# A change to a kernel

A Trainium2 kernel in raw Bass. Each change is traced through the code before it is run; then its result is given, and at the end why.

## The inputs

From the reference program:

~~~python
D_MODEL = 1024
BATCH = 1
SEQ = 256
DEPTH = 1
RET_HEADS = 4
RET_DK = 128
RET_DV = 256
RET_CHUNK = 128
ROPE_BASE = 10000.0
ATT_PATTERNS = ((128, 1), (512, 4), (2048, 16))
ATT_GROUPS = 3
ATT_HEADS_PER_GROUP = 4
ATT_HEADS = ATT_GROUPS * ATT_HEADS_PER_GROUP
ATT_DH = 128
ATT_QBLOCK = 128
REL_BUCKETS = 32
REL_MAX_EXACT = REL_BUCKETS // 2
REL_MAX_DIST = 2048
N_EXPERTS = 32
TOP_K = 4
D_EXPERT = D_MODEL
SWIGLU_LIMIT = 7.0
SWIGLU_ALPHA = 1.702
MOE_BLOCK = 128
EPS = 1e-6
GN_EPS = 1e-5
RET_QK_W = RET_HEADS * RET_DK
RET_V_W = RET_HEADS * RET_DV
ATT_W = ATT_HEADS * ATT_DH
ATT_OUT_W = ATT_HEADS_PER_GROUP * ATT_DH
IN_SPLITS = (RET_QK_W, RET_QK_W, RET_V_W, RET_V_W, ATT_W, ATT_W, ATT_W, D_MODEL, D_MODEL)
IN_W = 9728
DEPTH_2 = 2
N_MIXERS = 2
HEAD_DIM = 64
N_MIX_HEADS = 12
W_MIX = N_MIX_HEADS * HEAD_DIM
N_MEM_HEADS = 4
W_MEM = N_MEM_HEADS * HEAD_DIM
N_MEM = 256
GMLP_CHUNK = 128
MOBA_BLOCK = 256
MOBA_TOPK = 3
MOBA_Q_BLOCK = 64
LN_EPS = 1e-5
def setup_inputs(seed=0):
    out = dict(first_inputs(seed))
    for name, value in second_inputs(seed + 1).items():
        if name != "x":
            out[name + "_2"] = value
    return out
def setup_inputs(seed=0):
    import zlib
    import numpy as np
    out = dict(_drawn_inputs(seed))
    spreads = {}
    factors = {'g_mix': 4.208,
     'rel_bias': 5.609,
     'g_ffn': 3.565,
     'b_router': 5.51,
     'b_mlp1': 8.0,
     'b_mlp2': 45.157,
     'g_final': 2.715,
     'a_ln_v_g_2': 89.906,
     'a_ln_v_b_2': 91.574,
     'a_b_s_2': 8.948,
     'mem_2': 2.758,
     'w_mem_kv_2': 2.694}
    for name, (base, spread) in spreads.items():
        noise = np.random.default_rng([zlib.crc32(name.encode()), seed]).standard_normal(out[name].shape)
        drawn = base * np.exp(spread * noise) if base else spread * noise
        out[name] = __import__('jax').numpy.asarray(drawn.astype(out[name].dtype))
    for name, factor in factors.items():
        out[name] = (out[name] * factor).astype(out[name].dtype)
    return out
~~~

## The kernel

This version passes the check below. Parts that the changes do not touch are left out, as marked.

~~~python
import math
from contextlib import ExitStack
import numpy as np
import concourse.bass as bass
from concourse import mybir
FP32 = mybir.dt.float32
F32R = mybir.dt.float32r
I32 = mybir.dt.int32
ALU = mybir.AluOpType
ACT = mybir.ActivationFunctionType
AX = mybir.AxisListType
P = 128
S = 256
T = S // P
D = 1024
KC = D // P
N = 512
IN_W = 9728
RH, RDK, RDV = 4, 128, 256
PATTERNS = ((128, 1), (512, 4), (2048, 16))
AG, AH, ADH = 3, 4, 128
BUCKETS, MAX_EXACT, MAX_DIST = 32, 16, 2048
E = 32
CAP = 64
ROUNDS = S // CAP
LIMIT, SWISH = 7.0, 1.702
EPS, GN_EPS, LN_EPS = 1e-6, 1e-5, 1e-5
NEG = -1.0e30
HEADS, DH = 12, 64
W_MIX, W_MEM, M_HEADS, N_MEM = HEADS * DH, 256, 4, 256
# ... lines 31 to 33 left out
ALPHA = (2.0 * DEPTH_2) ** 0.25
SLOT = 2048
RING = 12
BANKS = 8
WIDE = 256
UNIT = SLOT // 2
BUFFERS = 4
TAB = 384
TABLES = {
# ... lines 43 to 46 left out
AT, TABLE_W = {}, {}
# ... lines 48 to 53 left out
def bucket_of(dist):
    ratio = np.log(np.maximum(dist, 1).astype(np.float32) / np.float32(MAX_EXACT)) / np.float32(math.log(MAX_DIST / MAX_EXACT))
    large = np.minimum(MAX_EXACT + (ratio * np.float32(BUCKETS - MAX_EXACT)).astype(np.int32), BUCKETS - 1)
    return np.where(dist < MAX_EXACT, dist, large)
def shape_constants():
    tables = {name: np.zeros((P, w), np.float32) for name, w in TABLE_W.items()}
    def put(name, value):
        table, a, w = AT[name]
        tables[table][:, a:a + w] = np.asarray(value, np.float32).reshape(P, w)
# ... lines 63 to 90 left out
class Job:
    def __init__(self, name, by, slots, units):
        self.name, self.by, self.slots, self.units = name, by, slots, units
        self.index = self.bank = self.freed = self.before = self.hi = None
        self.apart = False
class Jobs:
    def __init__(self, banks):
        self.banks, self.turn = list(banks), 0
        self.list, self.by_name, self.counts, self.last_in = [], {}, {"act": 0, "dve": 0}, {}
        self.jobs = self.highs = self.parts = self.taken = 0
        self.slots, self.units, self.released, self.raw_released = [], [], {}, {}
        self.takes = {}
    def _slot(self, kind, src):
# ... lines 104 to 114 left out
        return q
    def rows(self, w, col, n=N):
        per = SLOT // n
        total = w.shape[0] // P
        return [self._slot("rows", w[P * k:P * min(k + per, total), col:col + n].rearrange("(k p) n -> p k n", p=P)) for k in range(0, total, per)]
    def wide(self, w, col):
        return [self._slot("wide", w[:, col:col + WIDE].rearrange("(k p) n -> p k n", p=P))]
    def raw(self, src):
        return [self._slot("raw", src)]
    def add(self, name, by, slots=(), bank=None, high=False):
        job = Job(name, by, list(slots), [u for q in slots for u in self.slots[q][2]])
        job.index = self.jobs
        self.jobs += 1
        if bank is None:
            bank = self.banks[self.turn % len(self.banks)]
            self.turn += 1
        job.bank, job.before = bank, self.last_in.get(bank)
        self.last_in[bank] = job
        self.counts[by] += 1
        job.freed = self.counts[by]
        if high:
            self.highs += 1
            job.hi = self.highs
        self.list.append(job)
        self.by_name[name] = job
        self._release(job)
        return job
    def pair(self, name, by, slots, apart=False):
        for t in range(T):
            self.add(f"{name}t{t}", by, slots).apart = apart
    def piece(self, name, by, slots):
        job = Job(name, by, list(slots), [])
        self.list.append(job)
        if by == "pe":
            self.parts += 1
            self.raw_released[slots[-1]] = ("part", self.parts)
            return
        self.takes.setdefault(len(self.units) - 1, []).append(job)
        self.taken += 1
        job.freed = self.taken
        self.raw_released[slots[-1]] = ("taken", self.taken)
# ... lines 156 to 169 left out
    def full(self, name):
        return self.by_name[name].index + 1
# ... lines 172 to 174 left out
        def split(u):
            yield "split", u
            for job in self.takes.get(u, ()):
                yield "take", job
# ... lines 179 to 205 left out
class Stream:
    def __init__(self, nc, sem, jobs, ring, ring_slots, high, low):
        self.nc, self.jobs, self.ring, self.ring_slots, self.high, self.low = nc, jobs, ring, ring_slots, high, low
        self.full, self.part, self.taken = sem("full"), sem("part_done"), sem("slot_taken")
        self.freed = {"act": sem("freed_by_act"), "dve": sem("freed_by_dve")}
        self.slot_here = [sem(f"slot_here{k}") for k in range(ring_slots)]
        self.hi_ready, self.lo_ready = sem("hi_ready"), sem("lo_ready")
    def wait_tensor(self, eng, release):
        which, n = release
        eng.wait_ge({"full": self.full, "part": self.part, "taken": self.taken}[which], n)
    def wait_freed(self, eng, name):
        job = self.jobs.by_name[name]
        eng.wait_ge(self.freed[job.by], job.freed)
    def wait_here(self, eng, q):
        eng.wait_ge(self.slot_here[q % self.ring_slots], 16 * (q // self.ring_slots + 1))
    def load(self, sp, q):
        kind, src, _ = self.jobs.slots[q]
        if q >= self.ring_slots:
            old = q - self.ring_slots
            if self.jobs.slots[old][0] == "raw":
                self.wait_tensor(sp, self.jobs.raw_released[old])
            else:
                sp.wait_ge(self.lo_ready, self.jobs.slots[old][2][-1] + 1)
        k, n = src.shape[1], src.shape[2]
        at = (q % self.ring_slots) * SLOT
        sp.dma_start(self.ring[:, at:at + k * n].rearrange("p (k n) -> p k n", n=n), src).then_inc(self.slot_here[q % self.ring_slots], 16)
    def views(self, u):
        q, part, chunks, n = self.jobs.units[u]
        at = (q % self.ring_slots) * SLOT
        if self.jobs.slots[q][0] == "wide":
            raw = self.ring[:, at:at + SLOT].rearrange("p (k n) -> p k n", k=KC)[:, :, P * part:P * part + P]
            return raw, *(b[:, u % BUFFERS, :].rearrange("p (k n) -> p k n", k=KC) for b in (self.high, self.low))
        raw = self.ring[:, at + UNIT * part:at + UNIT * part + chunks * n]
        return raw, self.high[:, u % BUFFERS, 0:chunks * n], self.low[:, u % BUFFERS, 0:chunks * n]
    def split_high(self, act, u):
        raw, hi, _ = self.views(u)
        self.wait_here(act, self.jobs.units[u][0])
        if u >= BUFFERS:
            self.wait_tensor(act, self.jobs.released[u - BUFFERS])
        self.nc.scalar.copy(hi, raw).then_inc(self.hi_ready, 1)
    def split_low(self, dve, u):
        raw, hi, lo = self.views(u)
        dve.wait_ge(self.hi_ready, u + 1)
        self.nc.vector.tensor_tensor(lo, raw, hi.bitcast(FP32), ALU.subtract).then_inc(self.lo_ready, 1)
    def start(self, pe, job):
        if job.before is not None:
            pe.wait_ge(self.freed[job.before.by], job.before.freed)
    def natural(self, pe, jobs, outs, xh, xl, ready=None):
        units = jobs[0].units
        total = sum(self.jobs.units[u][2] for u in units)
        shared = len(units) - BUFFERS if jobs[0].apart else len(units)
        passes = [(u, range(T), True) for u in units[:shared]]
        for t in range(T):
            passes += [(u, (t,), t == T - 1) for u in units[shared:]]
        per = self.jobs.units[units[0]][2]
        for u, tiles, final in passes:
            _, _, chunks, n = self.jobs.units[u]
            pe.wait_ge(self.lo_ready, u + 1)
            if ready is not None:
                ready(u - units[0])
            k = per * (u - units[0])
            for c in range(chunks):
                hi, lo = (b[:, u % BUFFERS, n * c:n * c + n] for b in (self.high, self.low))
                for t in tiles:
                    s = slice(P * t, P * t + P)
# ... lines 271 to 275 left out
                k += 1
            if final and u != units[-1]:
                last.then_inc(self.part, 1)
    def transposed(self, pe, job, bank, xh, xl):
        for a, u in enumerate(job.units):
            pe.wait_ge(self.lo_ready, u + 1)
            for k in range(KC):
                out = bank[:, S * a:S * a + S]
                hi, lo = (b[:, u % BUFFERS, P * k:P * k + P] for b in (self.high, self.low))
                self.nc.tensor.matmul(out, hi, xh[:, k, :], start=k == 0, stop=False)
                self.nc.tensor.matmul(out, hi, xl[:, k, :], start=False, stop=False)
                last = self.nc.tensor.matmul(out, lo, xh[:, k, :], start=False, stop=k == KC - 1)
            last.then_inc(self.full if u == job.units[-1] else self.part, 1)
class Chain:
    def __init__(self, eng, sem):
        self.eng, self.sem, self.n = eng, sem, 0
    def __call__(self, ins):
        self.n += 1
        ins.then_inc(self.sem, 1)
        self.eng.wait_ge(self.sem, self.n)
    def mark(self, ins):
        self.n += 1
        ins.then_inc(self.sem, 1)
    def sync(self):
        self.eng.wait_ge(self.sem, self.n)
def free(tile, at, *shape):
    w = int(np.prod(shape))
    v = tile[:, at:at + w]
    if len(shape) == 1:
        return v
    names = "abcd"[:len(shape)]
    return v.rearrange("p (%s) -> p %s" % (" ".join(names), " ".join(names)), **{n: s for n, s in zip(names[1:], shape[1:])})
def const(M, name, *shape):
    table, a, w = AT[name]
    return free(M[table], a, *(shape or (w,)))
def mixer(nc, M, A, scratch):
    x_sb, bank, small = M["x"], M["bank"], M["small"]
    ctx = ExitStack()
    RING_MIX = 4
    base = M["base"]
    arena = ctx.enter_context(nc.sbuf_tensor("mixer_arena", [P, 18944], FP32))
    M = dict(M, mixer=ctx.enter_context(nc.sbuf_tensor("mixer_consts", [P, TABLE_W["mixer"]], FP32)))
    ring = ctx.enter_context(nc.sbuf_tensor("mixer_ring", [P, RING_MIX * SLOT], FP32))
    high = ctx.enter_context(nc.sbuf_tensor("mixer_w_hi", [P, BUFFERS, UNIT], F32R))
    low = ctx.enter_context(nc.sbuf_tensor("mixer_w_lo", [P, BUFFERS, UNIT], F32R))
    xh = ctx.enter_context(nc.sbuf_tensor("mixer_x_hi", [P, 2 * KC, S], F32R))
    xl = ctx.enter_context(nc.sbuf_tensor("mixer_x_lo", [P, 2 * KC, S], F32R))
# ... lines 323 to 345 left out
    mod4 = ctx.enter_context(nc.sbuf_tensor("mixer_mod", [P, 4, D // 4], FP32))[:, :, :]
# ... lines 347 to 355 left out
    jobs = Jobs(range(BANKS - 1))
    w_in = A["w_in"][0]
    ada_last = {}
    def ada_piece(g, j, by="dve"):
        if by == "dve":
            ada_last[g] = jobs.taken + 1
        jobs.piece(f"ada{g}.{j}", by, jobs.raw(A["w_ada"][0, 2 * P * j:2 * P * (j + 1), D * g:D * (g + 1)].rearrange("(k p) n -> p k n", p=P)))
    ada_left = [(g, j) for g in range(2, 6) for j in range(4)]
    def some_ada():
        if ada_left:
            g, j = ada_left.pop(0)
            ada_piece(g, j)
            if j == 3:
                jobs.add(f"ada{g}", "dve", bank=BANKS - 1)
# ... lines 370 to 375 left out
    for g in (1, 0):
        for j in range(4):
            ada_piece(g, j, "pe" if j == 1 + g else "dve")
    for name in ("col1", "col0a", "col0b"):
        jobs.add(name, "dve")
    def column(g, k):
        job = jobs.by_name["col1" if g else "col0a" if k < 4 else "col0b"]
        n = k if g else k % 4
        return job, bank[job.bank][:, n:n + 1]
    for name, col in (("rq", 0), ("rk", 512), ("rv0", 1024), ("rv1", 1536)):
        jobs.pair(name, "dve" if name in ("rq", "rk") else "act", jobs.rows(w_in, col))
        some_ada()
    for n in range(2):
        for t in range(T):
            jobs.add(f"rT{n}{t}", "act")
    for n in range(2):
        jobs.pair(f"rg{n}", "act", jobs.rows(w_in, 2048 + N * n))
        some_ada()
    units = [(h, t) for h in range(RH) for t in range(T)]
    fill = []
    for u in range(len(units) + 1):
        fill.append(([f"rs{u}"] if u < len(units) else []) + ([f"ry{u - 1}"] if u else []))
    fill += [[], []]
    for what, col in (("aq", 3072), ("ak", 4608)):
        for n in range(AG * AH // 2):
            jobs.add(f"{what}{n}", "act", jobs.wide(w_in, col + WIDE * n))
            for name in (fill.pop(0) if fill else []):
                jobs.add(name, "dve")
            if n % 2:
                some_ada()
    for g in range(AG - 1):
        jobs.pair(f"av{g}", "act", jobs.rows(w_in, 6144 + N * g))
        if g == 0:
            for n in range(4):
                jobs.add(f"retT{n}", "dve", high=True)
        some_ada()
    filler = [(f"av{AG - 1}", "act", w_in, 6144 + N * (AG - 1))]
    filler += [(f"{what}{half}", by, w, col + N * half)
              for what, by, w, col in (("ro", "act", A["w_ret_o"][0], 0), ("ga", "act", w_in, 7680), ("gb", "act", w_in, 8704)) for half in range(2)]
    for u in range(len(units) + 1):
        if u:
            for n in range(1 + units[u - 1][1]):
                jobs.add(f"pT{u - 1}{n}", "act")
        if u < len(units):
            jobs.add(f"sa{u}", "act")
            jobs.add(f"sb{u}", "act")
        if u > 1:
            jobs.add(f"ao{u - 1}", "dve", high=True)
        if filler:
            for _ in range(2 if u == 1 else 1):
                name, by, w, col = filler.pop(0)
                jobs.pair(name, by, jobs.rows(w, col))
            if u == 1:
                jobs.add("ao0", "dve", high=True)
        elif u == len(units) - 1:
            for n in range(8):
                jobs.add(f"mod{2 + n // 4}.{n % 4}", "act")
        some_ada()
    assert not filler and not ada_left
    for half in range(2):
        jobs.pair(f"to{half}", "dve", jobs.rows(A["w_att_o"][0], N * half))
    for n in range(8):
        jobs.add(f"mod{4 + n // 4}.{n % 4}", "act" if n // 4 else "dve")
    for t in range(T):
        for half in range(2):
            jobs.add(f"mT{t}{half}", "dve", high=True)
    for half in range(2):
        jobs.pair(f"wo{half}", "dve", jobs.rows(A["w_o"][0], N * half))
    with ctx:
        def sem(name):
            return ctx.enter_context(nc.semaphore("mix_" + name))
        stream = Stream(nc, sem, jobs, ring, RING_MIX, high, low)
        full, freed_by_act, freed_by_dve = stream.full, stream.freed["act"], stream.freed["dve"]
        wait_freed, xh_ready, ga_applied = stream.wait_freed, sem("xh_ready"), sem("ga_applied")
        const_here, table_here, x_here, tiny_here, rel_here = sem("const_here"), sem("table_here"), sem("x_here"), sem("tiny_here"), sem("rel_here")
        columns_ready, hx_high, hx_low, scale_ready, h_value = sem("columns_ready"), sem("hx_high"), sem("hx_low"), sem("scale_ready"), sem("h_value")
        ffn_row_here = sem("ffn_row_here")
        rel_ready, table_out, bias_here = sem("rel_ready"), sem("table_out"), sem("bias_here")
        dve_step, act_step = sem("dve_step"), sem("act_step")
        squares_ready, mean_ready, root_ready = sem("squares_ready"), sem("mean_ready"), sem("root_ready")
        h_ready, rot_ready = sem("h_ready"), sem("rot_ready")
        var_ready, ret_root_ready, ret_ready = sem("var_ready"), sem("ret_root_ready"), sem("ret_ready")
        max_ready, probs_ready, merged_ready, x_ready = sem("max_ready"), sem("probs_ready"), sem("merged_ready"), sem("x_ready")
        block = ctx.enter_context(nc.Block())
        def high_places(job, b, parts=None):
            parts = xh if parts is None else parts
            name = job.name
            if name.startswith("ao"):
                h, t = units[int(name[2:])]
                return parts[:, KC + h, P * t:P * t + P], b[:, 0:P]
            t, half = (int(name[4]) // 2, int(name[4]) % 2) if name.startswith("retT") else (int(name[2]), int(name[3]))
            at = 4 * half + (KC if name.startswith("retT") else 0)
            return parts[:, at:at + 4, P * t:P * t + P], b.rearrange("p (k s) -> p k s", k=4)
        @block.sync
        def _(sp):
            sp.dma_start(rows16[0:KC, :], A["c"][0].rearrange("(k p) -> k p", p=P)).then_inc(tiny_here, 16)
            sp.dma_start(rows16[KC:2 * KC, :], A["g_mix"][0].rearrange("(k p) -> k p", p=P)).then_inc(tiny_here, 16)
            sp.dma_start(rows16[2 * KC:4 * KC, :], A["b_ada"][0, 0:2 * D].rearrange("(k p) -> k p", p=P)).then_inc(tiny_here, 16)
            sp.dma_start(M["common"][:, :], A["table_common"]).then_inc(const_here, 16)
            sp.dma_start(x_sb[:, :, :], A["x"][0].rearrange("(t p) d -> p t d", p=P)).then_inc(x_here, 16)
            for q in range(len(jobs.slots)):
                stream.load(sp, q)
                if q == 8:
                    sp.dma_start(M["mixer"][:, :], A["table_mixer"]).then_inc(table_here, 16)
                    sp.dma_start(M["b12"][:, :], A["b_ada"][0].rearrange("(k n) -> k n", n=N)).then_inc(table_here, 16)
# ... lines 481 to 496 left out
        def _(act):
            chain = Chain(act, act_step)
            def rms_roots(src):
                for t in range(T):
                    nc.scalar.activation(hnat[:, t, :], src[:, t, :], ACT.Square, accum_out=sumsq[:, t:t + 1]).then_inc(squares_ready, 1)
                act.wait_ge(mean_ready, 1)
                nc.scalar.activation(rstd, rstd, ACT.Sqrt).then_inc(root_ready, 1)
            for what, job in jobs.sequence():
# ... lines 505 to 511 left out
                if job.hi:
# ... lines 513 to 515 left out
                    continue
                if job.by != "act":
                    if name in ("col0a", "col0b"):
                        act.wait_ge(freed_by_act, jobs.by_name["nT11"].freed)
# ... lines 520 to 583 left out
        def _(dve):
# ... lines 585 to 597 left out
            decay = const(M, "decay", 2, RH, P)
            def divide(u):
                w = P * (units[u][1] + 1)
                wait_freed(dve, f"sb{u}")
                step(nc.vector.tensor_tensor(rsum[:, u % 2:u % 2 + 1], lsum[:, u % 2, 0:1], lsum[:, u % 2, 1:2], ALU.add))
                step(nc.vector.reciprocal(rsum[:, u % 2:u % 2 + 1], rsum[:, u % 2:u % 2 + 1]))
                pr = probs[:, u % 2, :, 0:w]
                nc.vector.tensor_scalar(pr, pr, rsum[:, u % 2:u % 2 + 1], None, ALU.mult).then_inc(probs_ready, 1)
            def take(job):
                g, j = int(job.name[3]), int(job.name[5])
                at = (job.slots[0] % RING_MIX) * SLOT
                stream.wait_here(dve, job.slots[0])
                for k in range(2):
                    rows, c = ring[:, at + D * k:at + D * k + D], cs[:, 2 * j + k:2 * j + k + 1]
                    if j + k == 0:
                        if g > 2:
                            dve.wait_ge(full, jobs.full(f"ada{g - 1}"))
                        step(nc.vector.tensor_scalar(ada_sums[g], rows, c, None, ALU.mult))
                        continue
                    if k == 0:
                        dve.wait_ge(stream.taken, job.freed - 1)
                    ins = nc.vector.scalar_tensor_tensor(ada_sums[g], rows, c, ada_sums[g], ALU.mult, ALU.add)
                    if k == 0:
                        step(ins)
                    else:
                        ins.then_inc(stream.taken, 1)
            for what, job in jobs.sequence():
                if what == "split":
                    stream.split_low(dve, job)
                    continue
                if what == "take":
                    take(job)
                    continue
                name = job.name
                b = bank[job.bank]
                if job.hi:
                    dve.wait_ge(full, job.index + 1)
                    dve.wait_ge(xh_ready, job.hi)
                    dst, src = high_places(job, b, xl)
                    nc.vector.tensor_tensor(dst, src, high_places(job, b)[0].bitcast(FP32), ALU.subtract).then_inc(freed_by_dve, 1)
                    if name[:2] == "ao" and 1 < int(name[2:]) + 1 < len(units):
                        divide(int(name[2:]) + 1)
                    continue
                if job.by != "dve":
                    if name[:2] == "ga":
                        half, t = int(name[2]), int(name[4])
                        cols = slice(N * half, N * half + N)
                        wait_freed(dve, f"ro{half}t{t}")
                        wait_freed(dve, name)
                        nc.vector.tensor_tensor(m1[:, t, cols], m1[:, t, cols], sig[:, t, cols], ALU.mult).then_inc(ga_applied, 1)
                    if name[:2] == "sb":
                        u = int(name[2:])
                        w = P * (units[u][1] + 1)
                        ba = bank[jobs.by_name[f"sa{u}"].bank].rearrange("p (g k) -> p g k", k=S)[:, :, 0:w]
                        dve.wait_ge(full, jobs.full(name))
                        step.mark(nc.vector.tensor_reduce(mx2[:, u % 2, 0:1], ba, AX.XY, ALU.max))
                        step(nc.vector.tensor_reduce(mx2[:, u % 2, 1:2], b[:, 0:w], AX.X, ALU.max))
                        nc.vector.tensor_reduce(negmax[:, u % 2:u % 2 + 1], mx2[:, u % 2, :], AX.X, ALU.max, negate=True).then_inc(max_ready, 1)
                        if u < 2:
                            divide(u)
                    continue
                if name.startswith("ada"):
                    dve.wait_ge(full, job.index + 1)
                    nc.vector.tensor_copy(mod4[:, int(name[3:]) - 2, :], b[:, 0:D // 4]).then_inc(freed_by_dve, 1)
                    continue
                if name == "col1":
                    dve.wait_ge(full, job.index + 1)
                    step.sync()
                    nc.vector.tensor_tensor(scale_1, b[:, 0:KC], scale_1, ALU.add).then_inc(freed_by_dve, 1)
                    dve.wait_ge(freed_by_dve, job.freed)
                    nc.vector.tensor_tensor(scale, scale_1, g_col, ALU.mult).then_inc(scale_ready, 1)
                    continue
                if name in ("col0a", "col0b"):
                    dve.wait_ge(full, job.index + 1)
                    part = range(4) if name == "col0a" else range(4, KC)
                    nc.vector.tensor_tensor(shift[:, part[0]:part[0] + 4], b[:, 0:4], shift_b[:, part[0]:part[0] + 4], ALU.add).then_inc(freed_by_dve, 1)
                    dve.wait_ge(scale_ready, 1)
                    dve.wait_ge(freed_by_dve, job.freed)
                    wait_freed(dve, "nT11")
                    for k in [*part, None]:
                        if k is not None:
                            nc.vector.tensor_scalar(hT[:, k, :], nT[:, k, :], scale[:, k:k + 1], shift[:, k:k + 1], ALU.mult, ALU.add).then_inc(h_value, 1)
                        low = part[-1] if k is None else k - 1
                        if low >= part[0]:
                            dve.wait_ge(h_value, low + 1)
                            dve.wait_ge(hx_high, low + 1)
                            nc.vector.tensor_tensor(xl[:, low, :], hT[:, low, :], xh[:, low, :].bitcast(FP32), ALU.subtract).then_inc(hx_low, 1)
                    continue
                if name.startswith("mod"):
                    cols = slice(D // 4 * int(name[5]), D // 4 * (int(name[5]) + 1))
                    dve.wait_ge(full, job.index + 1)
                    dve.wait_ge(ffn_row_here, 16)
                    nc.vector.scalar_tensor_tensor(rows_mod[:, 2, cols], b[:, 0:D // 4], 1.0, g_ffn_row[:, cols], ALU.add, ALU.mult).then_inc(freed_by_dve, 1)
                    continue
                if name[:2] in ("rq", "rk"):
                    i, t = "qk".index(name[1]), int(name[3])
                    dve.wait_ge(full, job.index + 1)
                    if T * i + t:
                        dve.wait_ge(rot_ready, T * i + t)
# ... lines 697 to 758 left out
        def _(pe):
# ... lines 760 to 762 left out
            def bias_of(b, n, width):
                pick = ident[0:12, n:n + 1].to_broadcast([12, width])
                return nc.tensor.matmul(b, pick, b12[:, :], start=False, stop=True)
            for job in jobs.list:
                name = job.name
                if job.index is None:
                    if job.by == "pe":
                        g, j = int(name[3]), int(name[5])
                        stream.wait_here(pe, job.slots[0])
                        at = (job.slots[0] % RING_MIX) * SLOT
                        wait_freed(pe, "cT")
                        for k in range(KC):
                            col, out = column(g, k)
                            first = k in ((0,) if g else (0, 4))
                            if first:
                                stream.start(pe, col)
                            for a in range(2):
                                last = nc.tensor.matmul(out, ring[:, at + D * a + P * k:at + D * a + P * k + P], cs[:, 2 * j + a:2 * j + a + 1], start=first and a == 0, stop=False)
                        last.then_inc(stream.part, 1)
                    continue
                b = bank[job.bank]
                if len(job.units) and name[-2:] == "t1":
                    continue
                stream.start(pe, job)
                if name == "cT":
                    last = nc.tensor.transpose(b[:, 0:4 * KC], rows16[:, :], ident[0:4 * KC, 0:4 * KC])
                elif name.startswith("tab"):
                    g = int(name[3:])
                    if g == 0:
                        pe.wait_ge(rel_ready, 1)
                        pe.wait_ge(rel_here, 32)
                    last = nc.tensor.matmul(b[0:AH, 0:TAB], bias_rel[:, AH * g:AH * g + AH], onehot[:, g, :], start=True, stop=True)
                elif name.startswith("ada"):
                    g = int(name[3:])
# ... lines 797 to 799 left out
                    for i in range(4):
                        out = b[32 * i:32 * i + 32, 0:D // 4]
                        nc.tensor.matmul(out, ones[:, 0:32], ada_sums[g][:, D // 4 * i:D // 4 * (i + 1)], start=True, stop=False)
                    for i in range(4):
                        out = b[32 * i:32 * i + 32, 0:D // 4]
                        row = 2 * g + i // 2
                        last = nc.tensor.matmul(out, ident[0:12, row:row + 1].to_broadcast([12, 32]), b12[:, D // 4 * (i % 2):D // 4 * (i % 2 + 1)], start=False, stop=True)
                elif name.startswith("mod"):
                    g, i = int(name[3]), int(name[5])
                    wait_freed(pe, f"ada{g}")
                    r = 32 * i
                    last = nc.tensor.matmul(b[:, 0:D // 4], ones[r:r + 1, :], mod4[r:r + 1, g - 2, :], start=True, stop=True)
                elif name.startswith("col"):
                    g = int(name[3])
                    pe.wait_ge(stream.taken, ada_last[g])
                    for k in {"col1": range(KC), "col0a": range(4), "col0b": range(4, KC)}[name]:
                        last = nc.tensor.matmul(column(g, k)[1], ada_sums[g][:, P * k:P * k + P], ones[:, 0:1], start=False, stop=k == KC - 1 or (g == 0 and k == 3))
                elif name.startswith("nT") or name.startswith("mT"):
                    t, half = int(name[2]), int(name[3])
# ... lines 819 to 836 left out
                elif name.startswith("rs"):
                    h, t = units[int(name[2:])]
                    wait_freed(pe, "rT11")
                    for back in range(t + 1):
                        j = t - back
                        last = nc.tensor.matmul(b[:, P * back:P * back + P], qkT[:, 1, h, P * j:P * j + P], qkT[:, 0, h, P * t:P * t + P], start=True, stop=True)
                elif name.startswith("ry"):
                    u = int(name[2:])
# ... lines 845 to 852 left out
                elif name[:2] in ("sa", "sb"):
# ... lines 854 to 860 left out
                    for g in ((0, 1) if name[1] == "a" else (2,)):
                        out = b[:, S * (g % 2):S * (g % 2) + w]
                        nc.tensor.matmul(out, aqT[:, AH * g + h, P * t:P * t + P], akT[:, AH * g + h, 0:w], start=True, stop=False)
                        last = nc.tensor.matmul(out, anti, hankel[:, g, h, S - w:S], start=False, stop=True)
                elif name.startswith("pT"):
# ... lines 866 to 895 left out
def experts(nc, M, A):
    x_sb, psum, bank, small = M["x"], M["psum"], M["bank"], M["small"]
    ctx = ExitStack()
    ring = ctx.enter_context(nc.sbuf_tensor("expert_ring", [P, RING * SLOT], FP32))
    arena = ctx.enter_context(nc.sbuf_tensor("expert_arena", [P, 10752], FP32))
    actT = ctx.enter_context(nc.sbuf_tensor("expert_hT", [P, KC, S], FP32))
    bias = ctx.enter_context(nc.sbuf_tensor("expert_bias", [P, D + N], F32R))
    own = ctx.enter_context(nc.sbuf_tensor("expert_own", [P, 2, P], F32R))
    zeros = ctx.enter_context(nc.sbuf_tensor("expert_zeros", [1, N], F32R))
# ... lines 905 to 928 left out
    ident, ones, before = const(M, "ident"), const(M, "ones"), const(M, "before")
    halves, rows32 = const(M, "halves"), const(M, "rows32")
    numbers = const(M, "slots", ROUNDS, P)
    U, BA, BT, BY, BG = psum[:, 4 * N:6 * N], 4, 5, 6, 7
    UP, DOWN = 4, 2
    WIDE_SLOT = 2 * SLOT
    PAIRS = E // 2
    jobs = Jobs(range(BANKS))
# ... lines 937 to 944 left out
    with ctx:
        def sem(name):
            return ctx.enter_context(nc.semaphore("moe_" + name))
# ... lines 948 to 961 left out
        def wait_freed(eng, name):
            job = jobs.by_name[name]
            eng.wait_ge(freed[job.by], job.freed)
        def second_flag(eng):
            eng.wait_ge(flags_ready, 1)
            return eng.value_load(flags[0:1, 1:2], min_val=0, max_val=1)
        def further_rounds(eng, one_round, flag):
            with eng.If(flag == 1):
                with eng.Fori(1, ROUNDS) as r:
                    one_round(r)
            eng.nop()
        @block.sync
        def _(sp):
            def up_load(i, e, k, free_first):
                if free_first:
                    sp.wait_ge(up_used, (i - 1) * UP + k + 1)
                src = A["w_mlp1"][0, bass.ds(e, 1), 2 * P * k:2 * P * (k + 1), :].rearrange("o (p k) n -> p (o k n)", k=2)
                sp.dma_start(ring[:, WIDE_SLOT * k:WIDE_SLOT * (k + 1)], src).then_inc(up_here[k], 16)
            def down_load(i, e, k, free_first):
                if free_first:
                    sp.wait_ge(down_used, (i - 1) * DOWN + k + 1)
                src = A["w_mlp2"][0, bass.ds(e, 1), 4 * P * k:4 * P * (k + 1), :].rearrange("o (p k) n -> p (o k n)", k=4)
                sp.dma_start(ring[:, WIDE_SLOT * (UP + k):WIDE_SLOT * (UP + k + 1)], src).then_inc(down_here[k], 16)
# ... lines 985 to 1023 left out
            def gather_out(pairs, part):
                act.wait_ge(gathered, pairs * 2 + part + 1)
                nc.scalar.copy(xg[:, 4 * part:4 * part + 4], bank[BG].rearrange("p (k j s) -> p k j s", k=4, j=2)).then_inc(xg_ready, 1)
            def sigmoid(i):
                act.wait_ge(glu_ready, i + 1)
                nc.scalar.activation(sig, glu, ACT.Sigmoid, scale=SWISH).then_inc(sig_ready, 1)
            def y_out(i):
                act.wait_ge(down_used, (i + 1) * DOWN)
                nc.scalar.copy(y_sb, bank[BY]).then_inc(y_ready, 1)
            def aT_out(i):
                act.wait_ge(aT_full, i + 1)
                nc.scalar.copy(aT, bank[BA].rearrange("p (k s) -> p k s", k=4)).then_inc(aT_ready, 1)
# ... lines 1036 to 1107 left out
            def choose(r, p):
                nc.vector.tensor_tensor(pick, numbers[:, bass.ds(r, 1), 0:CAP].unsqueeze(1).to_broadcast([P, T, 2, CAP]),
                                        place[:, :, bass.ds(p * 2, 2)].unsqueeze(3).to_broadcast([P, T, 2, CAP]), ALU.is_equal).then_inc(picked, 1)
            def choose_own(e, par):
                nc.vector.tensor_scalar(own[:, par, :], halves, rows32[:, bass.ds(e, 1)], None, ALU.mult).then_inc(own_ready, 1)
            def gate(r, e):
                for t in range(T):
                    nc.vector.scalar_tensor_tensor(gated[:, t, :], numbers[:, bass.ds(r, 1), :].rearrange("p o s -> p (o s)"), place[:, t, bass.ds(e, 1)],
                                                   gates[:, t, bass.ds(e, 1)].to_broadcast([P, P]), ALU.is_equal, ALU.mult).then_inc(gated_ready, 1)
            def gatedT_out(i, par):
                dve.wait_ge(gatedT_full, i + 1)
                nc.vector.tensor_copy(gatedT[:, par], bank[BT][:, 0:T * P].rearrange("p (t s) -> p t s", t=T)).then_inc(gatedT_ready, 1)
            def activate(i):
                dve.wait_ge(up_used, (i + 1) * UP)
                both = U.rearrange("p (n two) -> p n two", two=2)
                nc.vector.tensor_scalar(glu, both[:, :, 0], LIMIT, None, ALU.min).then_inc(glu_ready, 1)
                nc.vector.tensor_scalar(lin, both[:, :, 1], LIMIT, -LIMIT, ALU.min, ALU.max).then_inc(lin_ready, 1)
                dve.wait_ge(lin_ready, i + 1)
                dve.wait_ge(glu_ready, i + 1)
                nc.vector.scalar_tensor_tensor(lin, lin, 1.0, glu, ALU.add, ALU.mult).then_inc(prod_ready, 1)
                dve.wait_ge(prod_ready, i + 1)
                dve.wait_ge(sig_ready, i + 1)
                nc.vector.tensor_tensor(act_out, lin, sig, ALU.mult).then_inc(a_ready, 1)
# ... lines 1131 to 1165 left out
        def _(pe):
            def start(name):
                job = jobs.by_name[name]
                if job.before is not None:
                    pe.wait_ge(freed[job.before.by], job.before.freed)
                return bank[job.bank]
            for t in range(T):
# ... lines 1173 to 1201 left out
            def gather(pairs, part, first_of_all=False):
                pe.wait_ge(picked, pairs + 1)
                if not first_of_all:
                    pe.wait_ge(xg_ready, pairs * 2 + part)
                for k in range(4):
                    for t in range(T):
                        at = 2 * P * (2 * part + k // 2) + k % 2
                        last = nc.tensor.matmul(bank[BG][:, P * k:P * k + P], hn[:, t, at:at + 2 * P - 1:2], pick[:, t].rearrange("p j s -> p (j s)"), start=t == 0, stop=t == T - 1)
                last.then_inc(gathered, 1)
# ... lines 1211 to 1225 left out
            def emptied(i):
                pe.wait_ge(aT_ready, i + 1)
                pe.wait_ge(gatedT_ready, i + 1)
            def down(i, j):
                nc.tensor.matmul(bank[BY], own[:, j, :], b2, start=True, stop=False)
                for k in range(KC):
                    if k % 4 == 0:
                        pe.wait_ge(down_here[k // 4], (i + 1) * 16)
                    for h in range(2):
                        at = WIDE_SLOT * UP + D * k + N * h
                        last = nc.tensor.matmul(bank[BY][CAP * h:CAP * h + CAP, :], aT[:, k % 4, CAP * (k // 4):CAP * (k // 4) + CAP], ring[:, at:at + N], start=False, stop=k == KC - 1)
                    if k % 4 == 3:
                        last.then_inc(down_used, 1)
            def transposes(i):
                pe.wait_ge(a_ready, i + 1)
                rows_of = act_out.rearrange("p (s k) -> p k s", k=4)
                for k in range(4):
                    last = nc.tensor.transpose(bank[BA][:, P * k:P * k + P], rows_of[:, k, :], ident)
                last.then_inc(aT_full, 1)
                pe.wait_ge(gated_ready, (i + 1) * T)
                for t in range(T):
                    last = nc.tensor.transpose(bank[BT][:, P * t:P * t + P], gated[:, t, :], ident)
                last.then_inc(gatedT_full, 1)
            def scatter(i, j):
                pe.wait_ge(y_ready, i + 1)
                for t in range(T):
                    for h in range(2):
                        nc.tensor.matmul(bank[2 * t + h], gatedT[CAP * h:CAP * h + CAP, j, t, :], y_sb[CAP * h:CAP * h + CAP, :], start=False, stop=False)
# ... lines 1254 to 1293 left out
def layer(nc, M, A, i, out=None):
    x_sb, bank, small = M["x"], M["bank"], M["small"]
    ctx = ExitStack()
    RING_LAYER = 4
    QK = W_MIX // P
    CAT, HID, MEM = KC, KC, 2 * KC
    arena = ctx.enter_context(nc.sbuf_tensor(f"layer{i}_arena", [P, 9728], FP32))
    ring = ctx.enter_context(nc.sbuf_tensor(f"layer{i}_ring", [P, RING_LAYER * SLOT], FP32))
    high = ctx.enter_context(nc.sbuf_tensor(f"layer{i}_w_hi", [P, BUFFERS, UNIT], F32R))
    low = ctx.enter_context(nc.sbuf_tensor(f"layer{i}_w_lo", [P, BUFFERS, UNIT], F32R))
    xh = ctx.enter_context(nc.sbuf_tensor(f"layer{i}_x_hi", [P, HID + FC2, S], F32R))
    xl = ctx.enter_context(nc.sbuf_tensor(f"layer{i}_x_lo", [P, HID + FC2, S], F32R))
    rows = free(M["base"], 0, 4, D)
# ... lines 1307 to 1321 left out
    jobs = Jobs(range(BANKS))
    w_kv, w_in = A["w_mem_kv_2"], A["b_w_in_2" if i else "a_w_in_2"][0]
    units = [("mem", 0, t) for t in range(T)]
    if i:
        units += [("self", c, t) for c in range(3) for t in range(T)]
    def scores(u):
        by = "act" if units[u][0] == "mem" else "dve"
        jobs.add(f"sa{u}", by)
        jobs.add(f"sb{u}", by)
    def weights_over(u):
        kind, c, t = units[u]
        for n in range(2 if kind == "mem" else t + 1):
            jobs.add(f"pT{u}:{n}", "act")
    def transposes(name):
        for t in range(T):
            for half in range(2):
                jobs.add(f"{name}{t}{half}", "dve", high=True)
    if i == 0:
        jobs.banks = list(range(BANKS // 2, BANKS))
# ... lines 1341 to 1344 left out
        jobs.banks, jobs.turn = list(range(BANKS)), 0
# ... lines 1346 to 1369 left out
        def some():
            if fill:
                name, col = fill.pop(0)
                if name[0] == "v":
                    jobs.pair(name, "act", jobs.rows(w_in, col, WIDE))
                else:
                    jobs.add(name, "act", jobs.wide(w_in, col))
# ... lines 1377 to 1397 left out
    with ctx:
        def sem(name):
            return ctx.enter_context(nc.semaphore(f"layer{i}_{name}"))
# ... lines 1401 to 1410 left out
        def two_parts(job, b, parts):
            name = job.name
            if name.startswith("ao"):
                kind, c, t = units[int(name[2:])]
                at = CAT + (QK if kind == "mem" else 2 * c)
                return parts[:, at:at + 2, P * t:P * t + P], b[:, 0:2 * P].rearrange("p (a s) -> p a s", a=2)
            if name.startswith("mixT"):
                at = CAT + 2 * int(name[4])
                return parts[:, at:at + 2, :], b.rearrange("p (a s) -> p a s", a=2)
            t, half = int(name[-2]), int(name[-1])
            at = 4 * half + (MEM if name[0] == "m" else 0)
            return parts[:, at:at + 4, P * t:P * t + P], b.rearrange("p (k s) -> p k s", k=4)
# ... lines 1423 to 1437 left out
        def _(pool):
            if i == 0:
                for n, name in enumerate(("a_ln_v_g_2", "a_ln_v_b_2")):
                    pool.dma_start(v_rows[:, n, :].unsqueeze(1), A[name][0:1, :].partition_broadcast(P)).then_inc(v_rows_here, 16)
                pool.wait_ge(sums_taken, 2 * T)
                pool.wait_ge(squares_ready, T)
                pool.dma_start(ws, A["a_w_s_2"][0].rearrange("g t s -> t g s")).then_inc(ws_here, 16)
            for n, name in enumerate(("ln_mix_g_2", "ln_mix_b_2", "ln_ffn_g_2", "ln_ffn_b_2")):
                pool.dma_start(rows[:, n, :].unsqueeze(1), A[name][i:i + 1, :].partition_broadcast(P)).then_inc(rows_here, 16)
            pool.wait_ge(rows_here, 64)
        @block.scalar
        def _(act):
            roots = [0]
            def take_root(t):
                roots[0] += 1
                act.wait_ge(var_ready, roots[0])
                nc.scalar.activation(root[:, t:t + 1], mv[:, t, 1:2], ACT.Sqrt).then_inc(root_ready, 1)
            def final_roots():
                for t in range(T):
                    act.wait_ge(x_sums_ready, 2 * (t + 1))
                    nc.scalar.activation(squares[:, t, :], x_sb[:, t, :], ACT.Square, accum_out=sumsq[:, t:t + 1]).then_inc(squares_ready, 1)
                act.wait_ge(mean_ready, 1)
                nc.scalar.activation(rstd, rstd, ACT.Sqrt).then_inc(fin_root_ready, 1)
# ... lines 1461 to 1530 left out
        def _(dve):
            step = Chain(dve, step_sem)
            roots = [0]
            def take_sums():
                for t in range(T):
                    for half in range(2):
                        cols = slice(N * half, N * half + N)
                        nc.vector.tensor_tensor(squares[:, t, cols], bank[2 * t + half], rows[:, 3, cols], ALU.mult).then_inc(sums_taken, 1)
                        dve.wait_ge(sums_taken, 2 * t + half + 1)
                        nc.vector.tensor_tensor(x_sb[:, t, cols], x_sb[:, t, cols], squares[:, t, cols], ALU.add).then_inc(x_sums_ready, 1)
            def final_norm():
                dve.wait_ge(squares_ready, T)
                nc.vector.tensor_scalar(rstd, sumsq, 1.0 / D, EPS, ALU.mult, ALU.add).then_inc(mean_ready, 1)
                dve.wait_ge(fin_root_ready, 1)
                step(nc.vector.reciprocal(rstd, rstd))
                dve.wait_ge(fin_here, 16)
                for t in range(T):
                    nc.vector.scalar_tensor_tensor(x_sb[:, t, :], x_sb[:, t, :], rstd[:, t:t + 1], g_fin, ALU.mult, ALU.mult).then_inc(fin_ready, 1)
            def norm(t, pieces, v, g, b, ready):
                step(nc.vector.bn_aggr(mv[:, t, :], stats[:, t, 0:pieces, :]))
                nc.vector.tensor_scalar(mv[:, t, 1:2], mv[:, t, 1:2], LN_EPS, None, ALU.add).then_inc(var_ready, 1)
                step.mark(nc.vector.scalar_tensor_tensor(v, v, mv[:, t, 0:1], g, ALU.subtract, ALU.mult))
                roots[0] += 1
                dve.wait_ge(root_ready, roots[0])
                step(nc.vector.reciprocal(root[:, t:t + 1], root[:, t:t + 1]))
                w = v.shape[1] // 2
                for half in range(2):
                    cols = slice(w * half, w * half + w)
                    nc.vector.scalar_tensor_tensor(v[:, cols], v[:, cols], root[:, t:t + 1], b[:, cols], ALU.mult, ALU.add).then_inc(ready, 1)
            def divide(u):
                kind, c, t = units[u]
                w = S if kind == "mem" else P * (t + 1)
                if kind == "mem":
                    wait_freed(dve, f"sb{u}")
                else:
                    dve.wait_ge(exp_ready, 2 * (u - T) + 2)
                step(nc.vector.reciprocal(lsum[:, u % 2, :], lsum[:, u % 2, :]))
                pr = probs[:, u % 2, :, 0:w]
                nc.vector.tensor_tensor(pr, pr, lsum[:, u % 2, :].unsqueeze(2).to_broadcast([P, 4, w]), ALU.mult).then_inc(probs_ready, 1)
            def hidden_low(n):
                wait_freed(dve, f"fu{n}")
                dve.wait_ge(hid_high, n + 1)
                places = (slice(None), slice(HID + 2 * n, HID + 2 * n + 2), slice(None))
                nc.vector.tensor_tensor(xl[places], hid[:, n % 2, :].rearrange("p (a s) -> p a s", a=2), xh[places].bitcast(FP32), ALU.subtract).then_inc(hid_low, 1)
            for what, job in jobs.sequence():
# ... lines 1576 to 1599 left out
                if name[:2] in ("sa", "sb"):
# ... lines 1601 to 1604 left out
                    if kind == "self":
                        w = P * (t + 1)
                        src = probs[:, u % 2, 2 * part:2 * part + 2, 0:w]
                        mask = causal[:, S - w:S].unsqueeze(1).to_broadcast([P, 2, w])
                        nc.vector.tensor_tensor(src, pair[:, :, 0:w], mask, ALU.add).then_inc(freed_by_dve, 1)
                        dve.wait_ge(freed_by_dve, job.freed)
                    nc.vector.tensor_reduce(negmax[:, u % 2, 2 * part:2 * part + 2], src, AX.X, ALU.max, negate=True).then_inc(max_ready, 1)
                    if name == "sb0":
                        divide(0)
# ... lines 1614 to 1657 left out
        def _(pe):
            def pair_of(job, at, ready=None):
                other = jobs.by_name[job.name[:-1] + "1"]
                stream.start(pe, other)
                stream.natural(pe, (job, other), [bank[j.bank][:, 0:jobs.slots[j.slots[0]][1].shape[2]] for j in (job, other)], xh[:, at:, :], xl[:, at:, :], ready)
            for job in jobs.list:
# ... lines 1664 to 1751 left out
                elif name.startswith("pr"):
                    wait_freed(pe, f"ao{len(units) - 1}")
                    if i == 0:
                        wait_freed(pe, "mixT2")
# ... lines 1756 to 1761 left out
def layers(nc, M, A, out):
    layer(nc, M, A, 0)
    layer(nc, M, A, 1, out)
def program(nc, A, out):
    scratch = nc.dram_tensor("bias_by_distance", (AG * AH, TAB), FP32, kind="Internal").ap()
    with ExitStack() as ctx:
        def sb(name, shape, dt=FP32):
            return ctx.enter_context(nc.sbuf_tensor(name, shape, dt))
        psum = ctx.enter_context(nc.psum_tensor("psum", [P, BANKS * N], FP32))
        M = {
# ... lines 1772 to 1788 left out
def kernel(**inputs):
# ... lines 1790 to 1796 left out
    for name, a in [*inputs.items(), *(("table_" + n, a) for n, a in tables.items()), ("onehot", onehot)]:
        a = _np.ascontiguousarray(a)
        arrays[f"in_{name}_dram"] = a
        A[name] = nc.dram_tensor(f"in_{name}_dram", a.shape, _mybir.dt.from_np(a.dtype), kind="ExternalInput").ap()
    out = nc.dram_tensor("out_dram", (1, S, D), FP32, kind="ExternalOutput").ap()
# ... lines 1802 to 1805 left out
~~~

## The check

Each version is built for the chip and then run in the instruction-level simulator with its race detector on. The run must end, and the outputs must be finite and agree with the reference within bounds. A version can fail by a data race, a semaphore race, a deadlock, NaN or inf, wrong values, a read of memory that it has not written, or a refusal by the build. The simulator fills memory that was never written with NaN and refuses most reads of bytes that still belong to an earlier tile.

## Change 1, to the kernel above

~~~diff
--- before.py
+++ after.py
@@ -412,6 +412,7 @@
     filler = [(f"av{AG - 1}", "act", w_in, 6144 + N * (AG - 1))]
     filler += [(f"{what}{half}", by, w, col + N * half)
               for what, by, w, col in (("ro", "act", A["w_ret_o"][0], 0), ("ga", "act", w_in, 7680), ("gb", "act", w_in, 8704)) for half in range(2)]
+    divided_at = {}
     for u in range(len(units) + 1):
         if u:
             for n in range(1 + units[u - 1][1]):
@@ -419,17 +420,15 @@
         if u < len(units):
             jobs.add(f"sa{u}", "act")
             jobs.add(f"sb{u}", "act")
-        if u > 1:
-            jobs.add(f"ao{u - 1}", "dve", high=True)
-        if filler:
-            for _ in range(2 if u == 1 else 1):
-                name, by, w, col = filler.pop(0)
-                jobs.pair(name, by, jobs.rows(w, col))
-            if u == 1:
-                jobs.add("ao0", "dve", high=True)
+        if filler and u < len(units):
+            name, by, w, col = filler.pop(0)
+            jobs.pair(name, by, jobs.rows(w, col))
+            divided_at[name + "t0"] = u
         elif u == len(units) - 1:
             for n in range(8):
                 jobs.add(f"mod{2 + n // 4}.{n % 4}", "act")
+        if u:
+            jobs.add(f"ao{u - 1}", "dve", high=True)
         some_ada()
     assert not filler and not ada_left
     for half in range(2):
@@ -635,10 +634,12 @@
                     dve.wait_ge(xh_ready, job.hi)
                     dst, src = high_places(job, b, xl)
                     nc.vector.tensor_tensor(dst, src, high_places(job, b)[0].bitcast(FP32), ALU.subtract).then_inc(freed_by_dve, 1)
-                    if name[:2] == "ao" and 1 < int(name[2:]) + 1 < len(units):
+                    if name[:2] == "ao" and int(name[2:]) + 1 < len(units) and int(name[2:]) + 1 not in divided_at.values():
                         divide(int(name[2:]) + 1)
                     continue
                 if job.by != "dve":
+                    if name in divided_at:
+                        divide(divided_at[name])
                     if name[:2] == "ga":
                         half, t = int(name[2]), int(name[4])
                         cols = slice(N * half, N * half + N)
@@ -653,8 +654,6 @@
                         step.mark(nc.vector.tensor_reduce(mx2[:, u % 2, 0:1], ba, AX.XY, ALU.max))
                         step(nc.vector.tensor_reduce(mx2[:, u % 2, 1:2], b[:, 0:w], AX.X, ALU.max))
                         nc.vector.tensor_reduce(negmax[:, u % 2:u % 2 + 1], mx2[:, u % 2, :], AX.X, ALU.max, negate=True).then_inc(max_ready, 1)
-                        if u < 2:
-                            divide(u)
                     continue
                 if name.startswith("ada"):
                     dve.wait_ge(full, job.index + 1)
~~~

### Trace

1. The hunks in order.
 - Hunk 1 adds `divided_at = {}`.
 - Hunk 2 allots one filler pair per trip u, records `divided_at[name + "t0"] = u`, and moves every `ao{u-1}` behind the filler pair (or the `mod` jobs) of trip u. Rotating banks 0..6, `job.hi`, `job.freed` and split order follow.
 - Hunk 3 makes DVE call `divide(n + 1)` at `ao{n}` only if n + 1 is absent from `divided_at.values()`, and otherwise at the recorded filler job. This touches `probs`, `rsum` and `probs_ready`.
 - Hunk 4 drops the `if u < 2: divide(u)` after `max_ready`.

2. The lists by hand. `units` has 8 entries, with u = 2h + t. `filler` has 7 pairs: av2, ro0, ro1, ga0, ga1, gb0, gb1.
 - Old order: u=0 av2; u=1 ro0 and ro1, then ao0; u=2 ao1, then ga0; u=3 ao2, then ga1; u=4 gb0; u=5 gb1; u=7 ao6, then the mods.
 - New order: u=0 av2; u=1 ro0, then ao0; u=2 ro1, then ao1; u=3 ga0, ao2; u=4 ga1, ao3; u=5 gb0, ao4; u=6 gb1, ao5; u=7 mods, ao6; u=8 ao7.
 - Both asserts hold: seven pops empty `filler`. `some_ada` is called 4 + 2 + 6 + 2 + 9 times for 16 pieces, so ada5 falls at the end of u=1 as before.

3. Is every unit divided once, in order? The names are `av2t0`:0, `ro0t0`:1, `ro1t0`:2, `ga0t0`:3, `ga1t0`:4, `gb0t0`:5 and `gb1t0`:6. All these jobs are "act", so DVE meets them under `if job.by != "dve"`. Unit 7 is not among the values, so `ao6` calls `divide(7)`. `probs_ready` therefore rises 1 to 8 in unit order, each time before the pT jobs of that unit in trip u+1.

4. Can the later `divide` block? `divide(u)` waits `wait_freed(dve, f"sb{u}")`, which ACT gives after `max_ready`; DVE issues that at sb{u}, earlier in the list. On PE the filler pair follows sb{u}, and nothing in the printed `natural` waits on `probs_ready`. No cycle appears there. At u=7 the mods stand ahead of `divide(7)`; they need ada2 and ada3, which were added long before.

5. Are `mx2`, `negmax` and `rsum` (index u % 2) safe? The max of unit u+2 comes on DVE after `divide(u)`, which waited on sb{u}. Unit 2 reuses slot 0 after `divide(0)` at av2t0. That order is closed by `wait_freed` and by the `step` waits.

6. Banks in rotation. An odd trip has 1 pT + sa + sb + 2 filler + ao = 6 jobs; an even trip from 2 has 7. For ro1t0 the seven back are sb2, sa2, pT11, pT10, ao0, ro0t1, ro0t0. `start` waits for ro0t0 to be freed, and the other tile's `before` is ro0t1. Both are freed by ACT, earlier in its list than ao0. The banks close, and it also shows that ro1's bank wait does not order it after ao0.

7. Who shares `xh` and `xl`? `high_places` gives for ao: `parts[:, KC + h, P * t:P * t + P]`. For retT it gives `at = 4 * half + KC`, so `parts[:, at:at + 4, ...]`, which is rows KC..KC+7. The retention output in rows 8..15 is the operand of the `w_ret_o` pairs ro0 and ro1, whose 8 row chunks match those 8 rows. The ao jobs write rows 8..11. ao0 (h=0, t=0) writes `xh[:, 8, 0:128]` and `xl[:, 8, 0:128]`, which are retT's chunk 0 for tile 0.

8. Question: has everything read retT's row 8 before ao0 replaces it? In the old list ro0 and ro1 both stood before ao0; that is what `range(2 if u == 1 else 1)` with ao0 afterwards did. In the new list ro0 precedes ao0 but ro1 is in trip 2. ro1 takes row 8 as its first chunk, in its first unit: `w_ret_o` half 1 has 8 chunks in 4 units of 2 chunks, and `per * (u - units[0])` starts at k = 0. So ro1's first matmuls for tile 0 read a place that ao0 writes first by list order. The printed DVE side waits only on `full` of ao0 and `xh_ready`, with no regard for ro1. ACT's high-part lines are left out. A wait there on ro1 would hold up ACT's exponentials of sa2 and sb2, which precede ro1 in the list.

9. Is PE's read of row 8 for ro1 ordered with ACT's and DVE's writes for ao0? Among PE's waits between the two jobs:
 - pT1 needs `probs_ready` at 2, given by `divide(1)` at ro0t0, before ao0 in DVE's order.
 - `start` of ro1 needs ro0t0 and ro0t1 (step 6).
 - `natural` needs `lo_ready` for ro1's first unit. ro1's first unit reuses the buffer of ro0's first unit, and that buffer is released by `last.then_inc(self.part, 1)` midway through ro0.

 If the split is taken in the list ahead of ao0, its `lo_ready` says nothing about ao0's `xh_ready` or its `freed_by_dve` increment. The body of `sequence` is left out, so the exact place is not shown. The skill's overview page states that engines run in parallel and are ordered only through semaphores, so PE may then read row 8 while ACT writes it.

10. If the split comes after ao0 instead, `lo_ready` follows `xh_ready` on DVE, and the read is ordered after the overwrite. ro1 then multiplies attention output of head 0 by `w_ret_o` rows 0..127. That gives finite, wrong values in `m1` columns 512..1023 of tile 0. Either branch loses the retention data.

11. Other overwrites: ao1 (row 8, tile 1) stands after ro1 in the new list, so PE order with `full` puts its writes after ro1's matmuls. ao2 onward are later still. `to` reads rows 8..11 only after all ao jobs. The ga step reads `m1` after `wait_freed(dve, f"ro{half}t{t}")`, and both ro pairs precede ga0. Those places hold.

12. Weighing: certain is that ao0 now writes `xh[:, 8, 0:128]` and `xl[:, 8, 0:128]` before ro1 consumes them in list order. No printed wait ties ro1's reads to ao0's writes, and the splits run ahead through four buffers, so an unordered access in SBUF between PE and ACT or DVE is the likelier first report. If the left-out sequence happens to order it, wrong values follow instead. The forecast is a data race, with wrong values as the close second.

Verdict before the run: it fails with a data race (chance of passing: 3 in 100).

### Result

The version failed with a data race.

~~~text
RaceCondition: Single-core race (core 0)
READ(mixer_x_hi) without proper synchronization with prior op WRITE(mixer_x_hi) which is Activation instruction #131, but this READ is only synchronized with Activation instructions through #130.
Prior Instruction I-541 : ACT TensorCopy wait:S[mix_full]>=76 out=[dt.float32r@mixer_x_hi_set+2048:[[4096, 128], [1, 128]]] in=[dt.float32@psum_set+1024:[[4096, 128], [1, 128]]]  update:S[mix_xh_ready]++1
Current Instruction I-2903 :  PE Matmult wait:S[mix_lo_ready]>=65 out=[dt.float32@psum_set:[[4096, 128], [1, 512]]] in=[dt.float32r@mixer_w_hi_set:[[4096, 128], [1, 512]], dt.float32r@mixer_x_hi_set+2048:[[4096, 128], [1, 128]]] start_tensor_calc=True stop_tensor_calc=False tile_size=(128, 128) tile_position=(0, 0) 
~~~

## Trying a fix

Steps 8 and 9 found it: PE's `mix_lo_ready` >= 65 belongs to unit 64, the first of ro1, reading `mixer_x_hi` +2048 (row 8, tile 0). ACT instruction #131, behind `mix_full` >= 76, is ao0's write there. Both ro pairs must precede ao0 again, with one `divide` per trip.

~~~diff
--- before.py
+++ after.py
@@ -422,7 +422,8 @@
             jobs.add(f"sb{u}", "act")
         if filler and u < len(units):
-            name, by, w, col = filler.pop(0)
-            jobs.pair(name, by, jobs.rows(w, col))
-            divided_at[name + "t0"] = u
+            divided_at[filler[0][0] + "t0"] = u
+            for _ in range(2 if u == 1 else 1):
+                name, by, w, col = filler.pop(0)
+                jobs.pair(name, by, jobs.rows(w, col))
         elif u == len(units) - 1:
             for n in range(8):
~~~

PE now issues ro1 before ao0, so `full` of ao0 also covers ro1's reads of row 8. The seven pairs end at trip 5; units 0 to 5 are divided at fillers, 6 at ao5 and 7 at ao6, once each and in order. The remaining risk is a left-out wait in ACT or `sequence` that dislikes ga, gb or mod jobs ahead of their ao job; the banks follow list order, so this weighs little. Chance of passing: 86 in 100.

The patched version passed the check.

The pass confirms that ro1 ahead of ao0 closes the race, and the check reported no second fault behind it; the patched version was not run on a chip. It cures the fault by list order, with no added wait. It gives up one pair per trip at trip 1, so trip 6 has no filler and `divide(6)` returns to ao5. The forecast said that left-out waits in ACT or `sequence` remained a risk; none showed.

## Why change 1 failed

The deciding rule is the overview page's: engines are ordered only through semaphores. Before the change, `for _ in range(2 if u == 1 else 1)` put ro1's matmuls ahead of ao0's on PE; the tensor engine page states that matmuls complete in program order, so a wait for ao0's `full` covered ro1's reads. Without that order a chip could give wrong values: ro1 may multiply attention output by `w_ret_o` (not run).

The trace in hindsight. The forecast of a data race was right, and step 8 decided it.

Step 1's "moves every `ao{u-1}` behind the filler pair (or the `mod` jobs) of trip u" holds for ao1 to ao6 only: ao0 already stood behind the pairs of trip 1, and trip 8 has neither a pair nor mods.

Step 6, "An odd trip has 1 pT + sa + sb + 2 filler + ao = 6 jobs; an even trip from 2 has 7", fails at the ends: trip 7 has 1 + 2 + 8 + 1 = 12 rotating jobs and trip 8 has 3. The seven jobs before ro1t0 are right.

Step 10, "Either branch loses the retention data", overstates: with nothing ordering them, PE may read before the copy. The message also settles step 9's doubt about `lo_ready` and rules out step 10's ordered branch.

Steps 8 and 9 rested partly on left-out lines: ACT's high copy, pT's wait and `_release`.

To carry over. When jobs are reordered in a list that several engines follow, check each buffer region that two jobs share: every reader of the old contents must stand, on the same engine and where that engine completes its work in order, in or before the job whose completion releases the overwrite, or be ordered ahead of the overwrite by another semaphore or an explicit drain.
